# A change to a kernel

A Trainium2 kernel in raw Bass. Each change is traced through the code before it is run; then its result is given, and at the end why.

## The inputs

From the reference program:

~~~python
D_MODEL = 1024
BATCH = 1
SEQ = 512
DEPTH = 2
DEC_BATCH = 8
DEC_SEQ = 1
PAST_LEN = 1024
PAGE_SIZE = 128
N_HEADS = 16
HEAD_DIM = D_MODEL // N_HEADS
N_KV_HEADS = 4
GROUP = N_HEADS // N_KV_HEADS
ROPE_FRACTION = 4
ROPE_THETA = 500000.0
N_IDX_HEADS = 8
IDX_DIM = 64
TOPK_MAX = 256
D_FF = 2816
CONV_W = 3
Q_BLOCK = 128
N_MIXERS = 2
N_A_LAYERS = (DEPTH + 1) // 2
N_B_LAYERS = DEPTH // 2
EPS = 1e-6
FORGET_BIAS_MEAN = 4.0
QKV_COLS = (N_HEADS + 2 * N_KV_HEADS) * HEAD_DIM
IN_A_COLS = QKV_COLS + N_IDX_HEADS * IDX_DIM + IDX_DIM + N_IDX_HEADS
IN_B_COLS = QKV_COLS + N_HEADS
A_SPLITS = (N_HEADS * HEAD_DIM, (N_HEADS + N_KV_HEADS) * HEAD_DIM, QKV_COLS,
            QKV_COLS + N_IDX_HEADS * IDX_DIM, QKV_COLS + N_IDX_HEADS * IDX_DIM + IDX_DIM)
B_SPLITS = (N_HEADS * HEAD_DIM, (N_HEADS + N_KV_HEADS) * HEAD_DIM, QKV_COLS)
kernel_name = 'hybrid_dsa_fox_convffn_adaln_step'
~~~

The reference program's inputs, by name, type and shape:

~~~text
x_prompt: float32 [1, 512, 1024]
x_sample: float32 [8, 1, 1024]
cache_k_a: float32 [1, 80, 128, 4, 64]
cache_v_a: float32 [1, 80, 128, 4, 64]
cache_kidx_a: float32 [1, 80, 128, 64]
cache_k_b: float32 [1, 80, 128, 4, 64]
cache_v_b: float32 [1, 80, 128, 4, 64]
cache_logf_b: float32 [1, 80, 128, 16]
state_conv: float32 [2, 8, 2, 2816]
page_table: int32 [8, 8]
c_prompt: float32 [1, 1024]
c_sample: float32 [8, 1024]
w_ada: float32 [2, 1024, 6144]
b_ada: float32 [2, 6144]
g_mix: float32 [2, 1024]
g_ffn: float32 [2, 1024]
w_in_a: float32 [1, 1024, 2120]
w_o_a: float32 [1, 1024, 1024]
w_in_b: float32 [1, 1024, 1552]
b_f: float32 [1, 16]
w_o_b: float32 [1, 1024, 1024]
w_up: float32 [2, 1024, 5632]
conv_w: float32 [2, 3, 2816]
conv_b: float32 [2, 2816]
w_down: float32 [2, 2816, 1024]
g_final: float32 [1024]
~~~

## The kernel

This version passes the check below. Parts that the changes do not touch are left out, as marked.

~~~python
from contextlib import ExitStack
import numpy as np
import concourse.bass as bass
from concourse import mybir
F32 = mybir.dt.float32
F32R = mybir.dt.float32r
I32 = mybir.dt.int32
ALU = mybir.AluOpType
ACT = mybir.ActivationFunctionType
AX = mybir.AxisListType
ds = bass.ds
P = 128
D = 1024
SEQ = 512
NS = 8
TOK = SEQ + NS
HT = TOK // 2
KC = D // P
NH, NKV, HD = 16, 4, 64
# ... lines 20 to 26 left out
DEPTH = 2
# ... lines 28 to 38 left out
NADA = 6 * D // P
CC = 9
PC = 256
R = 4
HK = 4
# ... lines 44 to 47 left out
K_D8 = K_D16 + 8
K_E16 = K_D8 + 8
K_E8 = K_E16 + 128
# ... lines 51 to 69 stand in the diff
            ("K1", [(s, W) for s in (0, 1)], 4),
            ("V1", [(s, W) for s in (2, 3, 0, 1)], 2),
            ("o1", [(s, W) for s in (2, 3, 0, 1)], 1),
            ("up1h", [(s, W) for s in (2, 3)], 1),
            ("up1", [(s, W) for s in (0, 1, 2, 3)], 5),
# ... lines 75 to 81 stand in the diff
    for name, body, turns in SECTIONS:
        val, per_f, per_v = value[name in GATHERED], [0] * R, [0] * R
        for s, inc in body:
# ... lines 85 to 94 left out
def fill(sec, i, j):
    body, f0, v0, per_f, per_v = RING[sec]
    s = body[j][0]
    nf = sum(1 for t, _ in body[:j] if t == s)
    nv = sum(inc for t, inc in body[:j + 1] if t == s)
    return s, i * per_f[s] + (f0[s] + nf), i * per_v[s] + (v0[s] + nv)
# ... lines 101 to 110 left out
def used(sec, i, j, h=1):
# ... lines 112 to 116 left out
def build(nc, I, O):
    with ExitStack() as ctx:
# ... lines 119 to 121 left out
        def S(name):
            if name not in sems:
                sems[name] = ctx.enter_context(nc.semaphore(name))
            return sems[name]
        ps = ctx.enter_context(nc.psum_tensor("ps", [P, 8, 512], F32))
        def pair(p, rows=P, lo=0):
            return ps[lo:lo + rows, 2 * p:2 * p + 2, 0:HT]
        const = sb("const", [P, K_N])
# ... lines 130 to 142 left out
        hH = sb("hH", [P, KC, TOK], F32R)
        hL = sb("hL", [P, KC, TOK], F32R)
        wH = sb("wH", [P, 2, HK, PC], F32R)
        wL = sb("wL", [P, 2, HK, PC], F32R)
        cT = sb("cT", [P, KC, 32])
        vT = sb("vT", [P, 40])
        badaT = sb("badaT", [P, DEPTH * NADA])
        cwT = sb("cwT", [P, FC, 40])
        cs0 = sb("cs0", [P, DEPTH, FC, NS])
        ada = sb("ada", [P, DEPTH * NADA, CC])
        modA = sb("modA", [P, KC, CC])
        sq = sb("sq", [P, 2, TOK])
        rt = sb("rt", [P, TOK])
        bfb = sb("bfb", [P, NH])
        small = sb("small", [P, 64])
# ... lines 158 to 180 left out
        OT = part(KC * TOK).rearrange("p (k t) -> p k t", k=KC)
# ... lines 182 to 197 left out
        iqT = OT
        ikT = part(TOK)
        sc = raw.rearrange("p b t -> p (b t)")
        sc = sc[:, 0:3 * SEQ].rearrange("p (t c) -> p t c", t=3)
        relu = fm.rearrange("p b t -> p (b t)")[:, 0:3 * SEQ].rearrange("p (b c) -> p b c", b=3)
# ... lines 203 to 241 left out
        def panel_ready(pe, sec, i, j):
            s, _, full = fill(sec, i, j)
            pe.wait_ge(S(full_name(sec, s)), full)
            return s
        def panel_used(ins, s):
            ins.then_inc(S(f"ring_free{s}"), 1)
        def slot_free(sp, sec, i, j):
            s, before, _ = fill(sec, i, j)
            sp.wait_ge(S(f"ring_free{s}"), before)
            return s
        def panel_view(s, cols=PC):
            return ring[:, s, :].rearrange("p (k c) -> p k c", c=PC)[:, :, 0:cols]
# ... lines 254 to 272 left out
        def phase_end(eng, me):
            phase_n[me] += 1
            eng.drain().then_inc(S(f"phase_{me}"), 1)
            for e in ENG:
                if e != me:
                    eng.wait_ge(S(f"phase_{e}"), phase_n[me])
        def settle(dve, n=0):
            dve.memset(scrap[0:1, n:n + 1], 0.0)
        def load_panel(sp, sec, i, j, w, k0, nk, c0, cols=PC):
# ... lines 282 to 287 stand in the diff
        def gather_rows(pool, out, cache, b):
            rows = cache.rearrange("g (u n) c -> (g u) (n c)", n=NPG)
            return pool.indirect_dma_start(out=out, out_offset=None, in_=rows,
                                           in_offset=bass.IndirectOffsetOnAxis(ap=idx[:, b:b + 1], axis=0))
        def gather_logf(pool, b):
            s = fill("logf", 0, 0)[0]
            gather_rows(pool, ring[:, s, b * P:b * P + P], I["cache_logf_b"], b).then_inc(S(full_name("logf", s)), 16)
        @block.sync
        def _(sp):
            sp.dma_start(cload[0:1, :], I["c_prompt"]).then_inc(S("in_vec"), 16)
            sp.dma_start(cload[1:CC, :], I["c_sample"]).then_inc(S("in_vec"), 16)
            sp.dma_start(vrow[0:DEPTH * NADA, :], I["b_ada"].rearrange("l (m p) -> (l m) p", p=P)).then_inc(S("in_vec"), 16)
            for n, g in enumerate(("g_mix", "g_ffn")):
                sp.dma_start(vrow2[16 * n:16 * n + 16, :], I[g].rearrange("l (m p) -> (l m) p", p=P)).then_inc(S("in_vec"), 16)
            sp.dma_start(vrow2[32:40, :], I["g_final"].rearrange("(m p) -> m p", p=P)).then_inc(S("in_vec"), 16)
            sp.dma_start(const[:, :], I["const"]).then_inc(S("in_const"), 16)
            with sp.Fori(0, 2) as i:
                for j in range(4):
                    load_panel(sp, "ada0a", i, j, I["w_ada"][0], 0, KC, (i * 4 + j) * PC)
            wa = I["w_in_a"][0]
# ... lines 308 to 322 stand in the diff
                    load_panel(sp, f"q{l}", i, 0, w_in, 0, KC, i * PC)
                for j in range(4):
# ... lines 325 to 333 stand in the diff
        def split_high(act, sec, i, j, h, nk=HK, cols=PC):
            s, _, full = fill(sec, i, j)
            if h == 0:
                act.wait_ge(S(full_name(sec, s)), full)
            act.wait_ge(S("w_used"), half_no(sec, i, j, h) + 1)
            act.activation(wH[:, h, 0:nk, 0:cols], panel_view(s)[:, HK * h:HK * h + nk, 0:cols], ACT.Copy).then_inc(S("w_hi"), 1)
        def split_low(eng, sec, i, j, h, nk=HK, cols=PC, sem="w_lo"):
            s, _, _ = fill(sec, i, j)
            eng.wait_ge(S("w_hi"), half_no(sec, i, j, h) + 1)
            eng.tensor_tensor(wL[:, h, 0:nk, 0:cols], panel_view(s)[:, HK * h:HK * h + nk, 0:cols],
                              wH[:, h, 0:nk, 0:cols].bitcast(F32), ALU.subtract).then_inc(S(sem), 1)
        def half_ready(pe, sec, i, j, h):
            s, _, _ = fill(sec, i, j)
# ... lines 347 to 403 stand in the diff
            elif n:
                eng.wait_ge(S(f"dn{n // 2 - 1}_free"), 4 + kc + 1)
        def pe_rms(pe, n, tiles=range(KC)):
            x_done(pe, n, 4)
            for kc in tiles:
                pe.wait_ge(S("rms_sq"), n * KC + kc + 1)
                for half in range(2):
                    ins = pe.matmul(ps[:, half, 0:HT], ones[:, :], sq[:, kc % 2, half * HT:half * HT + HT],
                                    start=(kc == 0), stop=(kc == KC - 1))
                ins.then_inc(S("rms_sum"), 1)
        def act_rms(act, n):
            for kc in range(KC):
                if n in NEXT and kc in (2, 6):
                    split_high(act, NEXT[n], 0, 0, kc // 4)
# ... lines 418 to 420 left out
                act.activation(sq[:, kc % 2, :], xT[:, kc, :], ACT.Square).then_inc(S("rms_sq"), 1)
            act.activation(scrap2[0:1, :], epsc[0:1, :], ACT.Sqrt)
            act.wait_ge(S("rms_sum"), n * KC + KC)
            act.activation(v520(rt[:, :]), pair(0), ACT.Sqrt, bias=epsc[:, 0:1], scale=1.0 / D).then_inc(S("rms_rt"), 1)
        def dve_rms(dve, n):
# ... lines 426 to 429 left out
            dve.reciprocal(rt[:, :], rt[:, :]).then_inc(S("rms_ri"), 1)
            dve.wait_ge(S("rms_ri"), n + 1)
        def normed(eng, n, kc):
            eng.tensor_tensor(hT[:, kc, :], xT[:, kc, :], rt[:, :], ALU.mult).then_inc(S("rms_t"), 1)
        def pool_normed(pool, n):
            pool.wait_ge(S("rms_ri"), n + 1)
            for kc in range(KC):
                normed(pool, n, kc)
        def act_mod(act, n, shift):
            for kc in range(KC + 1):
# ... lines 440 to 445 left out
                if kc >= 1:
                    act.wait_ge(S("rms_v"), n * KC + kc)
                    act.wait_ge(S("rms_s"), n * KC + kc)
                    act.activation(hH[:, kc - 1, :], hT[:, kc - 1, :], ACT.Copy).then_inc(S("rms_hi"), 1)
        def pool_mod(pool, n, shift):
            pool.wait_ge(S("rms_mod"), n + 1)
            for kc in range(KC):
                hs = hT[:, kc, SEQ:TOK]
                pool.wait_ge(S("rms_t"), n * KC + kc + 1)
                in_turn(pool, pool.tensor_tensor(hs, hs, modA[:, kc, 1:CC], ALU.mult))
                pool.tensor_tensor(hs, hs, shift[:, kc, 1:CC], ALU.add).then_inc(S("rms_s"), 1)
        def dve_gain(dve, n, scale, gain):
            dve.scalar_tensor_tensor(out=modA[:, :, :], in0=scale, scalar=1.0, in1=gain.unsqueeze(2).to_broadcast([P, KC, CC]),
# ... lines 459 to 465 stand in the diff
                    dve.tensor_tensor(hL[:, kc - 2, :], hT[:, kc - 2, :], hH[:, kc - 2, :].bitcast(F32), ALU.subtract)\
                        .then_inc(S("rms_lo"), 1)
# ... lines 468 to 488 left out
        def pe_head(pe, l):
            tag, sec = f"hd{l}", f"head{l}"
            T = TILES[l]
# ... lines 492 to 518 left out
        def act_head(act, l):
            tag = f"hd{l}"
            T = TILES[l]
            def tok_major(t):
# ... lines 523 to 525 left out
                big, new, c0 = {"k": (ktok, knew, P * (t % 2)), "v": (Vt, vnew, P * (t % 2)),
# ... lines 527 to 529 left out
                act.activation(dst, ps[0:NS, 7, 0:rows], ACT.Copy).then_inc(S(f"{tag}_tok"), 1)
            sec = f"head{l}"
            for t in range(len(T) + 2):
                if t < len(T):
                    pn, m0, rows, _ = T[t]
# ... lines 535 to 537 left out
                    act.wait_ge(S("w_used"), used(sec, 0, pn))
# ... lines 539 to 547 left out
                    act.activation(v520(raw[0:rows, t % 3, :]), pair(t % 2, rows), ACT.Copy).then_inc(S(f"{tag}_raw"), 1)
# ... lines 549 to 554 left out
            for src, new, name in ((ktok, knew, "k"), (Vt, vnew, "v")):
                act.dma_start(O[f"{name}_{x}_p"].rearrange("(t p) c -> p t c", p=P), src).then_inc(S("stores"), 16)
                act.dma_start(O[f"{name}_{x}_s"], new[0:NS, :]).then_inc(S("stores"), 16)
# ... lines 558 to 560 left out
        def dve_head(dve, l):
            tag = f"hd{l}"
            T = TILES[l]
            ch = Chain(dve)
            for t in range(len(T)):
# ... lines 566 to 584 left out
                dve.tensor_tensor(fm[0:rows, t % 3, :], sq[0:rows, 0, :], sq[0:rows, 1, :], ALU.add).then_inc(S(f"{tag}_fm"), 1)
        def pool_head(pool, l):
            tag = f"hd{l}"
            T = TILES[l]
# ... lines 589 to 608 left out
        def pe_score(pe):
            def turn(b):
                s = panel_ready(pe, "kidx", b // 2, b % 2)
# ... lines 612 to 615 left out
            def dots(b):
                pe.wait_ge(S("sk_qz"), b + 1)
                pe.wait_ge(S("sk_evac"), 1 + b * 2 + 2)
                for c in range(2):
                    ins = pe.matmul(ps[:, 6 + c, :], iqz[0:HD, b % 2, :], ikb[0:HD, c * 512:c * 512 + 512], start=False, stop=False)
# ... lines 621 to 640 stand in the diff
            pe.wait_ge(S("sk_rs"), 3)
            pe.wait_ge(S("sk_iwbd"), 1)
# ... lines 643 to 645 left out
        def act_score(act):
            def keys(b):
                if b == 0:
                    act.wait_ge(S("stores"), 16 * STORES[0])
                s, before, _ = fill("kidx", b // 2, b % 2)
                act.wait_ge(S(f"ring_free{s}"), before + 1)
                act.wait_ge(S("sk_dots"), 1 + b)
# ... lines 653 to 666 stand in the diff
                act.activation(by_token(Rsb)[:, 4 * c:4 * c + 4, :], ps[0:64, 6 + c, :].rearrange("p (n k) -> p n k", n=4), ACT.Relu)\
                    .then_inc(S("sk_rs"), 1)
            act.wait_ge(S("sk_new"), 1)
            act.activation(Rsb[:, PAST:PAST + 1], small[0:64, 0:1], ACT.Relu).then_inc(S("sk_rs"), 1)
        def pool_score(pool):
            in_turn(pool, pool.memset(iqz[0:HD, :, 64:P], 0.0))
            pool.tensor_copy(iqall[0:HD, 0:64].rearrange("p (b h) -> p h b", h=NIH), iqT[0:HD, :, SEQ:TOK]).then_inc(S("pl_iq"), 1)
            pool.wait_ge(S("pl_iq"), 1)
            for i in range(4):
                for j in range(2):
                    gather(pool, "kidx", i, j, I["cache_kidx_a"], i * 2 + j, HD)
                for j in range(2):
                    pool.wait_ge(S("sk_dots"), 1 + (i * 2))
                    pool.tensor_tensor(iqz[0:HD, j, 0:64], iqall[0:HD, 0:64], colmask8[:, ds(i * 2 + j, 1), :].rearrange("p o c -> p (o c)"),
                                       ALU.mult).then_inc(S("sk_qz"), 1)
        def dve_score(dve):
# ... lines 683 to 685 left out
            for u in range(3 * NIH):
                qt, h = u // NIH + 1, u % NIH
                w = (qt + 1) * P
                dve.wait_ge(S("sc_relu"), u + 1)
                iw = ikw[:, qt, HD + h:HD + h + 1]
                if h == 0:
                    ins = dve.tensor_scalar(sc[:, qt - 1, 0:w], relu[:, u % 3, 0:w], iw, None, ALU.mult)
                else:
                    ins = dve.scalar_tensor_tensor(out=sc[:, qt - 1, 0:w], in0=relu[:, u % 3, 0:w], scalar=iw,
                                                   in1=sc[:, qt - 1, 0:w], op0=ALU.mult, op1=ALU.add)
                ins.then_inc(S("sc_acc"), 1)
                dve.wait_ge(S("sc_acc"), u + 1)
                if h == NIH - 1:
                    ch.link(dve.tensor_tensor(sc[:, qt - 1, 0:w], sc[:, qt - 1, 0:w], const[:, K_CAU + SEQ - w:K_CAU + SEQ], ALU.add))
            dve.wait_ge(S("sk_iwt"), 1)
            dve.tensor_copy(iwbd[0:64, :], ps[0:64, 2, 0:NS]).then_inc(S("sk_iwbd"), 1)
# ... lines 702 to 707 stand in the diff
        def dve_topk(dve):
            ch = Chain(dve)
# ... lines 710 to 716 stand in the diff
                dve.tensor_scalar(maskP[:, qt, 0:w], sc[:, qt - 1, 0:w], 0.5 * TAKEN, NEG, ALU.is_gt, ALU.mult)
        def act_logf(act):
# ... lines 719 to 724 left out
            act.activation(e, e, ACT.Ln, bias=ones[:, 0:1]).then_inc(S("lf_act"), 1)
# ... lines 726 to 754 left out
        def pe_logf(pe):
            tri = const[:, K_TRI:K_TRI + 896]
            slot, before, _ = fill("logf", 0, 0)
            pe.wait_ge(S(f"ring_free{slot}"), before + 1)
# ... lines 759 to 777 left out
        def pe_qpart(pe, sec, i, n, part):
# ... lines 779 to 788 left out
            if kc == HK - 1:
                if t == 1:
                    ins.then_inc(S("w_used"), 1)
# ... lines 792 to 798 left out
        def pe_units(pe, l, g, n, nxt):
            K = HD + GR
            pe.wait_ge(S("at_q"), n * 2 + 3)
            for u in range(NU + 5):
                if u < NU:
# ... lines 804 to 807 left out
                    pe.matmul(ps[:, u % 2, 0:w], qst[0:K, hh, qt * P:qt * P + P],
                              kaug[0:K, ds(g, 1), 0:w].rearrange("p o t -> p (o t)"), start=True, stop=True).then_inc(S("at_s"), 1)
# ... lines 810 to 841 left out
        def pe_attn(pe, l):
            n0 = l * NKV
# ... lines 844 to 866 left out
        def act_attn(act, l):
            n0 = l * NKV
# ... lines 869 to 905 left out
        def dve_attn(dve, l):
            n0 = l * NKV
# ... lines 908 to 983 left out
        def pool_attn(pool, l):
            for j in range(2):
                gather(pool, f"K{l}", 0, j, I[f"cache_k_{'ab'[l]}"], j, PC)
            for g in range(NKV):
                n, half = g + l * NKV, 64 * (g % 2)
# ... lines 989 to 1047 left out
        def act_samp(act, l):
            with act.Fori(0, 4) as i:
                for j in range(2):
                    b = i * 2 + j
                    slot, before, _ = fill(f"K{l}", i, j)
                    act.wait_ge(S("sp_qk"), 1 + b + 8 * l)
                    for c in range(4):
# ... lines 1055 to 1058 left out
                        act.activation(KT[:, c, 0:512], ps[:, c, :], ACT.Copy).then_inc(S("sp_kt"), 1)
# ... lines 1060 to 1062 left out
            act.activation(ssm[:, 4:5], ssm[:, 0:1], ACT.Exp, bias=ssm[:, 2:3], scale=SCALE).then_inc(S("sp_e"), 1)
            act.wait_ge(S("sp_ptr"), 1 + l)
            act.activation(PTs.rearrange("p (a j) c -> p a (j c)", a=2), ps[:, 0:2, :], ACT.Copy).then_inc(S("sp_pts"), 1)
            act.activation(pnT[0:NS, :], ps[0:NS, 2, 0:P], ACT.Copy).then_inc(S("sp_pts"), 1)
            for h in range(2):
                act.activation(hH[:, HK * h:HK * h + HK, 0:SEQ], OT[:, HK * h:HK * h + HK, 0:SEQ], ACT.Copy).then_inc(S("o_hi"), 1)
        def pool_samp(pool, l):
            K, V = (I[f"cache_{x}_{'ab'[l]}"] for x in "kv")
# ... lines 1071 to 1090 left out
        def o_low(dve, l, n, cols):
            k = slice(0, KC) if n == 2 else slice(HK * n, HK * n + HK)
            dve.wait_ge(S("o_hi"), 3 * l + n + 1)
            dve.tensor_tensor(hL[:, k, cols], OT[:, k, cols], hH[:, k, cols].bitcast(F32), ALU.subtract).then_inc(S("o_lo"), 1)
# ... lines 1095 to 1145 left out
        def act_out(act, l):
            act.activation(hH[:, :, SEQ:TOK], OT[:, :, SEQ:TOK], ACT.Copy).then_inc(S("o_hi"), 1)
# ... lines 1148 to 1150 left out
        def dve_out(dve, l):
            ch = Chain(dve)
            o_low(dve, l, 2, slice(SEQ, TOK))
            for j in range(5):
                if j < 4:
                    for h in range(2):
                        split_low(dve, f"o{l}", 0, j, h)
                if j >= 1:
                    dve.wait_ge(S("w_used"), used(f"o{l}", 0, j - 1))
                    for m in (2 * j - 2, 2 * j - 1):
                        residual(dve, ch.link, l, 2, m, m % 4).then_inc(S(f"o{l}_res"), 1)
                        dve.wait_ge(S(f"o{l}_res"), m + 1)
        def pe_up(pe, l):
# ... lines 1164 to 1172 stand in the diff
                    two(tag, i, q, i * 2 + (1 + q))
            pe.wait_ge(S("up_acv"), 2 + l * FC + FC)
            pe.wait_ge(S("up_bfree"), l * FC + FC + 2)
            pe.wait_ge(S("up_afree"), l * FC + FC + 2)
# ... lines 1177 to 1182 left out
        def act_up(act, l):
            tag = f"up{l}"
            def out(f, t):
# ... lines 1186 to 1189 left out
                act.activation(v520(aS[:, t, 2:2 + TOK]), pair(2 * t), ACT.Copy).then_inc(S("up_afree"), 1)
                act.wait_ge(S("up_afree"), f + (l * FC + 3))
                cw = cwT[:, fr, :].rearrange("p o c -> p (o c)")
                act.activation(cvA[:, t, 0:SEQ], aS[:, t, 0:SEQ], ACT.Identity, scale=cw[:, 20 * l + 16:20 * l + 17],
                               bias=cw[:, 20 * l + 19:20 * l + 20]).then_inc(S("up_c1"), 1)
# ... lines 1195 to 1197 left out
            def two(sec, i, q, k, nxt):
                for h in range(2):
                    split_high(act, sec, i, 2 * q + 1, h)
                act.wait_ge(S("w_used"), used(sec, i, 2 * q))
# ... lines 1202 to 1209 stand in the diff
                two(tag, i, 0, i * 2 + 1, (tag, i, 2))
                two(tag, i, 1, i * 2 + 2, (tag, i + 1, 0))
            act_group(act, l, 0, 0, 0)
            for q in range(NCV):
                n = min(4, FC - 4 * q)
                act.wait_ge(S("up_cvt"), l * NCV + q + 1)
                act.activation(cvrow[0:10, 4 * q * P:(4 * q + n) * P], ps[0:10, 6 + q % 2, 0:n * P], ACT.Copy).then_inc(S("up_cvo"), 1)
# ... lines 1217 to 1219 left out
            act.dma_start(O["conv_s"][l, :, 0, :], I["state_conv"][l, :, 1, :]).then_inc(S("stores"), 16)
        def dve_up(dve, l):
# ... lines 1222 to 1234 left out
            def gates(done, k):
                dve.wait_ge(S("w_used"), done)
# ... lines 1237 to 1254 left out
        def pool_up(pool, l):
            tag = f"up{l}"
            def tile(f, t):
                pool.wait_ge(S("up_c1"), l * FC + f + 1)
                pool.tensor_copy(acv[:, ds(f, 1), :].rearrange("p o c -> p (o c)"), aS[:, t, SEQ:SEQ + 10]).then_inc(S("up_acv"), 1)
# ... lines 1260 to 1282 left out
        def act_group(act, l, i, n, h):
            g0, nk = GROUPS[n][0] + HK * h, halves_of(n)[h][1]
            if i == 0:
                act.wait_ge(S("up_bfree"), l * FC + 2 + g0 + nk)
            act.activation(hH[:, HK * h:HK * h + nk, :], gT[:, g0:g0 + nk, :], ACT.Copy).then_inc(S("g_hi"), 1)
        def dve_group(dve, l, i, n, h):
            g0, nk = GROUPS[n][0] + HK * h, halves_of(n)[h][1]
# ... lines 1290 to 1302 left out
        def dve_down(dve, l):
            tag = f"dn{l}"
            dve_group(dve, l, 0, 0, 0)
            def sums(i, q):
                dve.wait_ge(S("w_used"), used(tag, i, 4 + q))
# ... lines 1308 to 1328 left out
        def _(pe):
# ... lines 1330 to 1347 left out
            pe.wait_ge(S("pr_tab"), 1)
            pe.matmul(ps[:, 1, 256:256 + NS], const[0:NPG, K_E16:K_E16 + P], tablef[:, :], start=True, stop=True).then_inc(S("pr_pages"), 1)
# ... lines 1350 to 1369 stand in the diff
                pe_attn(pe, l)
                phase_end(pe, "pe")
# ... lines 1372 to 1374 left out
                pe_rms(pe, 2 * l + 1, range(HK, KC))
                pe_up(pe, l)
                pe_down(pe, l)
                pe_rms(pe, 2 * l + 2, range(HK, KC))
            phase_end(pe, "pe")
            for n in range(FIN_GROUPS):
                t, half = n // 2, n % 2
# ... lines 1382 to 1391 left out
        def _(act):
            act.dma_start(xload, I["x_prompt"][0].rearrange("(t p) d -> p t d", p=P)).then_inc(S("in_x"), 16)
            act.dma_start(xsload[0:NS, :], I["x_sample"].rearrange("b o d -> (b o) d")).then_inc(S("in_x"), 16)
            for l in range(DEPTH):
                act.dma_start(crow[20 * l:20 * l + 16, :], I["state_conv"][l].rearrange("b w f -> (b w) f")).then_inc(S("in_conv"), 16)
                act.dma_start(crow[20 * l + 16:20 * l + 19, :], I["conv_w"][l]).then_inc(S("in_conv"), 16)
                act.dma_start(crow[20 * l + 19:20 * l + 20, :], I["conv_b"][l:l + 1, :]).then_inc(S("in_conv"), 16)
            act.dma_start(table[:, :], I["page_table"].rearrange("b j -> j b"), allow_slow_non_contiguous=True).then_inc(S("in_table"), 16)
            act.dma_start(bfb[:, :], I["b_f"].partition_broadcast(P)).then_inc(S("in_bf"), 16)
            act.wait_ge(S("pr_vec"), 1)
            act.wait_ge(S("pr_cz"), 1)
            act.activation(cT[:, :, 0:CC], ps[:, 0, 0:KC * CC].rearrange("p (k c) -> p k c", k=KC), ACT.Silu).then_inc(S("pr_silu"), 1)
            act.activation(badaT[:, :], ps[:, 1, 0:96], ACT.Copy)
            act.activation(vT[:, :], ps[:, 1, 96:136], ACT.Copy)
            for kc in range(KC):
                act.wait_ge(S("pr_x"), kc + 1)
                act.activation(xT[:, kc, 0:SEQ], ps[:, 2 + 2 * (kc % 2), :], ACT.Copy).then_inc(S("pr_xe"), 1)
                act.activation(xT[:, kc, SEQ:TOK], ps[:, 3 + 2 * (kc % 2), 0:NS], ACT.Copy).then_inc(S("pr_xe"), 1)
            act.wait_ge(S("pr_cw"), 1)
            for h in range(2):
                act.activation(cwT[:, 11 * h:11 * h + 11, :], ps[:, 6 + h, 0:440].rearrange("p (k c) -> p k c", k=11), ACT.Copy)\
# ... lines 1413 to 1436 stand in the diff
                act_attn(act, l)
                phase_end(act, "act")
# ... lines 1439 to 1442 left out
                act_mod(act, 2 * l + 1, ada[:, base + 3 * KC:base + 4 * KC, :])
# ... lines 1444 to 1451 left out
            for n in range(FIN_GROUPS):
                t, half = n // 2, n % 2
                act.wait_ge(S("fi_t"), n + 1)
                if t < QT:
                    if t >= 2 and half == 0:
                        act.wait_ge(S(f"fi_out{t % 2}"), 16 * (t // 2))
                    act.activation(ytok[:, t % 2, half * 512:half * 512 + 512], ps[:, n % 4, :], ACT.Copy).then_inc(S("fi_y"), 1)
# ... lines 1459 to 1461 left out
                else:
                    act.activation(ysam[0:NS, half * 512:half * 512 + 512], ps[0:NS, n % 4, :], ACT.Copy).then_inc(S("fi_y"), 1)
# ... lines 1464 to 1470 left out
        def _(dve):
# ... lines 1472 to 1475 left out
            dve.memset(cT[:, :, :], 0.0).then_inc(S("pr_cz"), 1)
# ... lines 1477 to 1481 left out
            for l in range(DEPTH):
# ... lines 1483 to 1486 left out
                u = sq[:, 0, 0:FC * NS].rearrange("p (k c) -> p k c", k=FC)
# ... lines 1488 to 1493 left out
            for h in range(2):
                split_low(dve, "head0", 0, 0, h)
# ... lines 1496 to 1505 stand in the diff
                    dve.wait_ge(S("in_bf"), 16)
                dve_head(dve, l)
# ... lines 1508 to 1515 stand in the diff
                dve_attn(dve, l)
                phase_end(dve, "dve")
# ... lines 1518 to 1520 left out
                dve_gain(dve, 2 * l + 1, ada[:, base + 4 * KC:base + 5 * KC, :], vT[:, 16 + 8 * l:24 + 8 * l])
# ... lines 1522 to 1531 left out
        def _(pool):
# ... lines 1533 to 1539 left out
            pool_normed(pool, 0)
            phase_end(pool, "pool")
# ... lines 1542 to 1549 stand in the diff
                else:
                    in_turn(pool, pool.memset(kaug[64:68, :, 0:SEQ], 0.0))
                pool.dma_start(qst[HD:HD + GR, :, 0:SEQ], I["hsel"]).then_inc(S("in_hsel"), 16)
                pool.wait_ge(S("in_hsel"), 16 * (l + 1))
                pool_mod(pool, 2 * l, ada[:, base:base + KC, :])
# ... lines 1555 to 1557 left out
                    for b in range(NS):
                        gather_logf(pool, b)
# ... lines 1560 to 1566 stand in the diff
                pool_samp(pool, l)
                phase_end(pool, "pool")
                for t in range(2):
                    pool.memset(aS[:, t, 0:2], 0.0)
                pool_mod(pool, 2 * l + 1, ada[:, base + 3 * KC:base + 4 * KC, :])
# ... lines 1572 to 1574 left out
def _constants():
# ... lines 1576 to 1578 left out
    half = HD // 4 // 2
# ... lines 1580 to 1614 left out
def kernel(**inputs):
# ... lines 1616 to 1618 left out
    arrays, I, O = {}, {}, {}
    def give(name, a):
        a = np.ascontiguousarray(a)
        arrays[f"in_{name}"] = a
        I[name] = nc.dram_tensor(f"in_{name}", a.shape, mybir.dt.from_np(a.dtype), kind="ExternalInput").ap()
# ... lines 1624 to 1628 left out
    const, hsel = _constants()
    give("const", const)
    give("hsel", hsel)
    for name, shape, _ in _OUTS:
        O[name] = nc.dram_tensor(f"out_{name}", shape, F32, kind="ExternalOutput").ap()
# ... lines 1634 to 1636 left out
~~~

## The check

Each version is built for the chip and then run in the instruction-level simulator with its race detector on. The run must end, and the outputs must be finite and agree with the reference within bounds. A version can fail by a data race, a semaphore race, a deadlock, NaN or inf, wrong values, a read of memory that it has not written, or a refusal by the build. The simulator fills memory that was never written with NaN and refuses most reads of bytes that still belong to an earlier tile. The race detector takes semaphore waits and drains, with what follows from them, as order. Queue order serves between TensorE's matmuls and transposes, except in the row-tile case below; on another engine it does not order a compute instruction's write after an earlier compute instruction's read, whatever the distance. It also counts as data races, when nothing orders them, two engines on one PSUM bank and 32-partition quadrant, reads included; two matmuls from different row tiles of one tiling mode into one bank and quadrant; and two Pool instructions in which different Q7 cores both read or both write the same 16 partitions, the cores being counted from each operand's start partition. A wait on an engine's compute instruction covers its earlier compute instructions. Most reads of SBUF or PSUM bytes last written under another tensor's name are refused, padding included.

## Change 1, to the kernel above

~~~diff
--- before.py
+++ after.py
@@ -51,19 +51,22 @@
 K_B16 = K_E8 + 64
 K_SUM = K_B16 + 1
 K_N = K_SUM + CC
+NSC = 18
+NUP = 8 + NSC
 W = 16
 SECTIONS = [("ada0a", [(s, W) for s in (0, 1, 2, 3)], 2),
             ("head0", [(s, W) for s in (0, 1, 2, 3, 0)], 1),
             ("kidx", [(s, W) for s in (1, 2)], 4),
-            ("ada0b", [(s, W) for s in (3, 0, 1, 2)], 4),
+            ("ada0b", [(s, W) for s in (3, 0)], NSC // 2),
             ("q0", [(3, W)], 4),
             ("K0", [(s, W) for s in (1, 2)], 4),
             ("V0", [(s, W) for s in (3, 0, 1, 2)], 2),
             ("o0", [(s, W) for s in (3, 0, 1, 2)], 1),
             ("up0h", [(s, W) for s in (3, 0)], 1),
-            ("up0", [(s, W) for s in (1, 2, 3, 0)], 5),
-            ("dn0", [(s, W) for s in (1, 2, 3, 0, 1, 2)], 2),
-            ("ada1", [(s, W) for s in (3, 0, 1, 2)], 6),
+            ("ada1h", [(s, W) for s in (1, 2)], 1),
+            ("up0", [(s, W) for s in (3, 0, 3, 0)], 5),
+            ("ada1", [(s, W) for s in (1, 2, 1, 2)], 5),
+            ("dn0", [(s, W) for s in (3, 0, 1, 2, 3, 0)], 2),
             ("head1", [(s, W) for s in (3, 0, 1)], 1),
             ("logf", [(2, W * NS)], 1),
             ("q1", [(3, W)], 4),
@@ -75,7 +78,7 @@
             ("dn1", [(s, W) for s in (0, 1, 2, 3, 0, 1)], 2)]
 GROUPS = [(0, FC - 16), (FC - 16, 8), (FC - 8, 8)]
 GATHERED = ("kidx", "K0", "V0", "logf", "K1", "V1")
-DIRECT = ("ada0a", "ada0b", "ada1")
+DIRECT = ("ada0a", "ada0b", "ada1h", "ada1")
 def _ring_counts():
     fills, out = [1] * R, {}
     value = {True: [0] * R, False: [0] * R}
@@ -282,6 +285,8 @@
             s = slot_free(sp, sec, i, j)
             src = w.rearrange("(k p) c -> p k c", p=P)[:, k0:k0 + nk, ds(c0, cols)]
             sp.dma_start(panel_view(s, cols)[:, 0:nk, :], src).then_inc(S(f"ring_full{s}"), 16)
+        def load_ada(sp, sec, i, j, n):
+            load_panel(sp, sec, i, j, I["w_ada"][n // (NADA // 2)], 0, KC, n % (NADA // 2) * PC)
         def gather(pool, sec, i, j, cache, b, cols):
             s = slot_free(pool, sec, i, j)
             gather_rows(pool, ring[:, s, 0:NPG * cols], cache, b).then_inc(S(full_name(sec, s)), 16)
@@ -308,15 +313,11 @@
             IQ0, IK0 = QKV, QKV + NIH * HD
             for j, (c0, cols) in enumerate(((NH * HD, PC), (NH * HD + PC, PC), (IK0, 72), (IQ0, PC), (IQ0 + PC, PC))):
                 load_panel(sp, "head0", 0, j, wa, 0, KC, c0, cols)
-            with sp.Fori(0, 4) as i:
-                for j in range(4):
-                    load_panel(sp, "ada0b", i, j, I["w_ada"][0], 0, KC, (i * 4 + j) * PC + 2 * D)
+            for x in range(NSC):
+                load_ada(sp, "ada0b", x // 2, x % 2, 8 + x)
             for l in range(DEPTH):
                 w_in = wa if l == 0 else I["w_in_b"][0]
                 if l == 1:
-                    with sp.Fori(0, 6) as i:
-                        for j in range(4):
-                            load_panel(sp, "ada1", i, j, I["w_ada"][1], 0, KC, (i * 4 + j) * PC)
                     for j, (c0, cols) in enumerate(((NH * HD, PC), (NH * HD + PC, PC), (QKV, NH))):
                         load_panel(sp, "head1", 0, j, w_in, 0, KC, c0, cols)
                 with sp.Fori(0, NKV) as i:
@@ -325,9 +326,15 @@
                     load_panel(sp, f"o{l}", 0, j, I[f"w_o_{'ab'[l]}"][0], 0, KC, j * PC)
                 for j in range(2):
                     load_panel(sp, f"up{l}h", 0, j, I["w_up"][l], 0, KC, j * FF)
+                if l == 0:
+                    for j in range(2):
+                        load_ada(sp, "ada1h", 0, j, NUP + j)
                 with sp.Fori(0, 5) as i:
                     for j in range(4):
                         load_panel(sp, f"up{l}", i, j, I["w_up"][l], 0, KC, (i * 2 + (1 + j // 2)) * PC + (j % 2) * FF)
+                        if l == 0 and j % 2 == 1:
+                            for x in range(j - 1, j + 1):
+                                load_panel(sp, "ada1", i, x, I["w_ada"][1], 0, KC, (i * 4 + (NUP + 2 + x - NADA // 2)) * PC)
                 with sp.Fori(0, 2) as i:
                     for j in range(6):
                         load_panel(sp, f"dn{l}", i, j, I["w_down"][l], *GROUPS[j // 2], (i * 2 + j % 2) * PC)
@@ -347,57 +354,62 @@
             pe.wait_ge(S("w_lo"), half_no(sec, i, j, h) + 1)
             if h == 1:
                 pe.sem_inc(S(f"ring_free{s}"), 1)
+        def mm_tile(pe, h, t, p, k0, nk, first, last, wait=None):
+            for kc in range(nk):
+                if wait is not None:
+                    wait(k0 + kc)
+                for n, (w, mov) in enumerate(((wH, hH), (wH, hL), (wL, hH))):
+                    for half in range(2):
+                        ins = pe.matmul(ps[:, 2 * p + half, 0:HT], w[:, h, kc, t * P:t * P + P],
+                                        mov[:, k0 + kc, half * HT:half * HT + HT],
+                                        start=(first and kc == 0 and n == 0), stop=(last and kc == nk - 1 and n == 2))
+            return ins
         def mm_half(pe, h, pairs, k0, nk, first, last, wait=None):
             for t, p in enumerate(pairs):
-                for kc in range(nk):
-                    if wait is not None and t == 0:
-                        wait(k0 + kc)
-                    for n, (w, mov) in enumerate(((wH, hH), (wH, hL), (wL, hH))):
-                        for half in range(2):
-                            ins = pe.matmul(ps[:, 2 * p + half, 0:HT], w[:, h, kc, t * P:t * P + P],
-                                            mov[:, k0 + kc, half * HT:half * HT + HT],
-                                            start=(first and kc == 0 and n == 0), stop=(last and kc == nk - 1 and n == 2))
+                ins = mm_tile(pe, h, t, p, k0, nk, first, last, wait if t == 0 else None)
             ins.then_inc(S("w_used"), 1)
         def mm_panel(pe, sec, i, j, pairs, wait=None):
             for h in range(2):
                 half_ready(pe, sec, i, j, h)
                 mm_half(pe, h, pairs, HK * h, HK, h == 0, h == 1, wait)
-        def ada_panel(pe, sec, n, x):
-            s = panel_ready(pe, sec, x // 4, x % 4)
+        def ada_panel(pe, sec, i, j, bank):
+            s = panel_ready(pe, sec, i, j)
             for kc in range(KC):
                 q = 32 * (kc % 4)
-                ins = pe.matmul(ps[q:q + 32, n % 4, 0:PC], cT[:, kc, :], panel_view(s)[:, kc, :], start=(kc < 4), stop=(kc >= 4))
+                ins = pe.matmul(ps[q:q + 32, bank, 0:PC], cT[:, kc, :], panel_view(s)[:, kc, :], start=(kc < 4), stop=(kc >= 4))
             panel_used(ins, s)
-        def ada_turn(pe, n):
+        def ada_turn(pe, n, x, bank, c0=0):
             pe.wait_ge(S("ad_row"), n + 1)
             for m in range(2):
-                ins = pe.matmul(ps[:, 4 + n % 4, CC * m:CC * m + CC], sq[:, n % 2, m * P:m * P + P], const[:, K_SUM:K_SUM + CC],
-                                start=True, stop=True)
+                c = c0 + CC * m
+                ins = pe.matmul(ps[:, bank, c:c + CC], sq[:, x % 2, m * P:m * P + P], const[:, K_SUM:K_SUM + CC], start=True, stop=True)
             ins.then_inc(S("ad_turn"), 1)
-        def pe_ada(pe, sec, panels, n0):
-            for x in range(panels + 1):
-                if x < panels:
-                    ada_panel(pe, sec, n0 + x, x)
-                if x >= 1:
-                    ada_turn(pe, n0 + x - 1)
-        def ada_row(act, sec, n, x):
-            s, before, _ = fill(sec, x // 4, x % 4)
+        def ada_row(act, sec, i, j, x, bank):
+            s, before, _ = fill(sec, i, j)
             act.wait_ge(S(f"ring_free{s}"), before + 1)
-            if n >= 2:
-                act.wait_ge(S("ad_turn"), n - 1)
-            act.activation(sq[:, n % 2, 0:PC], ps[:, n % 4, 0:PC], ACT.Copy).then_inc(S("ad_row"), 1)
-        def ada_result(act, n):
+            act.activation(sq[:, x % 2, 0:PC], ps[:, bank, 0:PC], ACT.Copy).then_inc(S("ad_row"), 1)
+        def ada_result(act, n, bank, c0=0):
             act.wait_ge(S("ad_turn"), n + 1)
             for m in range(2):
-                mt = 2 * n + m
-                act.activation(ada[:, mt, :], ps[:, 4 + n % 4, CC * m:CC * m + CC], ACT.Identity, bias=badaT[:, mt:mt + 1])
-        def act_ada(act, sec, panels, n0):
-            for x in range(panels + 1):
-                if x < panels:
-                    ada_row(act, sec, n0 + x, x)
-                if x >= 1:
-                    ada_result(act, n0 + x - 1)
-        NEXT = {1: "up0h", 3: "up1h"}
+                mt, c = n * 2 + m, c0 + CC * m
+                ins = act.activation(ada[:, ds(mt, 1), :].rearrange("p o c -> p (o c)"), ps[:, bank, c:c + CC], ACT.Identity,
+                                     bias=badaT[:, ds(mt, 1)])
+            ins.then_inc(S("ad_out"), 1)
+        def pe_ada(pe):
+            for n in range(9):
+                if n < 8:
+                    ada_panel(pe, "ada0a", n // 4, n % 4, n % 4)
+                if n >= 1:
+                    ada_turn(pe, n - 1, n - 1, 4 + (n - 1) % 4)
+        def act_ada(act):
+            for n in range(9):
+                if n < 8:
+                    if n >= 2:
+                        act.wait_ge(S("ad_turn"), n - 1)
+                    ada_row(act, "ada0a", n // 4, n % 4, n, n % 4)
+                if n >= 1:
+                    ada_result(act, n - 1, 4 + (n - 1) % 4)
+        NEXT = {1: "up0h", 2: "head1", 3: "up1h"}
         def x_done(eng, n, kc):
             if n % 2 == 1:
                 eng.wait_ge(S(f"o{n // 2}_res"), kc + 1)
@@ -459,7 +471,7 @@
                                      op0=ALU.add, op1=ALU.mult).then_inc(S("rms_mod"), 1)
         def dve_mod(dve, n):
             for kc in range(KC + 2):
-                if n % 2 == 1 and kc < KC:
+                if n and kc < KC:
                     normed(dve, n, kc)
                 if kc >= 2:
                     dve.wait_ge(S("rms_hi"), n * KC + kc - 1)
@@ -621,20 +633,30 @@
                 ins.then_inc(S("sk_dots"), 1)
             for c in range(2):
                 pe.matmul(ps[:, 6 + c, :], zeros[0:HD, :], const[0:HD, 0:512], start=True, stop=False)
+            def modulation(x):
+                if x >= 1:
+                    pe.wait_ge(S("ad_out"), 8 + x - 1)
+                    ada_turn(pe, 8 + x - 1, x - 1, 3)
+                if x < NSC:
+                    ada_panel(pe, "ada0b", x // 2, x % 2, 5)
             for u in range(3 * NIH):
                 qt, h = u // NIH + 1, u % NIH
-                if u >= 4:
-                    pe.wait_ge(S("sc_relu"), u - 3)
-                pe.matmul(ps[:, u % 4, 0:(qt + 1) * P], iqT[0:HD, h, qt * P:qt * P + P], ikT[0:HD, 0:(qt + 1) * P],
+                if u >= 3:
+                    pe.wait_ge(S("sc_relu"), u - 2)
+                pe.matmul(ps[:, u % 3, 0:(qt + 1) * P], iqT[0:HD, h, qt * P:qt * P + P], ikT[0:HD, 0:(qt + 1) * P],
                           start=True, stop=True).then_inc(S("sc_dot"), 1)
+                if u % 4:
+                    modulation(3 * (u // 4) + u % 4 - 1)
                 if u % 3 == 1:
                     turn(u // 3)
                 if u % 3 == 2 and u >= 3:
                     dots(u // 3 - 1)
+            modulation(NSC)
             dots(NS - 1)
             for c in range(2):
                 pe.matmul(ps[:, 6 + c, :], zeros[0:HD, :], const[0:HD, 0:512], start=False, stop=True)
             pe.wait_ge(S("sc_relu"), 3 * NIH)
+            pe.wait_ge(S("ad_out"), 8 + NSC)
             pe.matmul(ps[0:64, 3, 0:NS], iqall[0:HD, 0:64], ikT[0:HD, SEQ:TOK], start=True, stop=True).then_inc(S("sk_all"), 1)
             pe.wait_ge(S("sk_iwx"), 1)
             pe.transpose(ps[0:64, 2, 0:NS], iwx[0:NS, :], ident[0:NS, 0:NS]).then_inc(S("sk_iwt"), 1)
@@ -653,14 +675,22 @@
                 for c in range(2):
                     act.activation(ikb[0:HD, :].rearrange("p (n e t) -> p n e t", e=2, t=P)[:, :, c, :],
                                    ps[64 * c:64 * c + 64, 4, :].rearrange("p (n t) -> p n t", t=P), ACT.Copy).then_inc(S("sk_evac"), 1)
+            def modulation(x):
+                if x >= 1:
+                    ada_result(act, 8 + x - 1, 3)
+                if x < NSC:
+                    ada_row(act, "ada0b", x // 2, x % 2, x, 5)
             for u in range(3 * NIH):
                 w = (u // NIH + 2) * P
                 act.wait_ge(S("sc_dot"), u + 1)
                 if u >= 3:
                     act.wait_ge(S("sc_acc"), u - 2)
-                act.activation(relu[:, u % 3, 0:w], ps[:, u % 4, 0:w], ACT.Relu).then_inc(S("sc_relu"), 1)
+                act.activation(relu[:, u % 3, 0:w], ps[:, u % 3, 0:w], ACT.Relu).then_inc(S("sc_relu"), 1)
+                if u % 4:
+                    modulation(3 * (u // 4) + u % 4 - 1)
                 if u % 3 == 2:
                     keys(u // 3)
+            modulation(NSC)
             act.wait_ge(S("sk_all"), 1)
             act.wait_ge(S("sc_acc"), 3 * NIH)
             for c in range(2):
@@ -702,6 +732,7 @@
             dve.wait_ge(S("sk_all"), 1)
             dve.tensor_tensor_reduce(small[0:64, 8:16], ps[0:64, 3, 0:NS], diag8, 1.0, 0.0, ALU.mult, ALU.add, small[0:64, 0:1])\
                 .then_inc(S("sk_new"), 1)
+            dve_topk(dve)
             dve.wait_ge(S("sk_score"), 1)
             dve.tensor_copy(scs[0:NS, 0:PAST].rearrange("p (a c) -> p a c", a=2), ps[0:NS, 0:2, :])
             ch.link(dve.tensor_copy(scs[0:NS, PAST:PAST + 1], ps[0:NS, 2, 16:17]))
@@ -710,7 +741,7 @@
             dve.tensor_copy(maskP[:, 0, 0:P], const[:, K_CAU + SEQ - P:K_CAU + SEQ])
             for qt in range(1, QT):
                 w = (qt + 1) * P
-                scores, m8 = sc[:, qt - 1, 0:w], small[:, 0:8]
+                scores, m8 = sc[:, qt - 1, 0:w], small[:, 16:24]
                 for n in range(NSEL_P // 8):
                     ch.link(dve.max(m8, scores))
                     ch.link(dve.match_replace(scores, m8, scores, TAKEN))
@@ -1164,9 +1195,24 @@
             tag = f"up{l}"
             def two(sec, i, q, k, wait=None):
                 pe.wait_ge(S("up_afree"), k * 2 + (l * FC + 2))
+                if l == 0:
+                    pe.wait_ge(S("ad_out"), k * 2 + NUP)
                 mm_panel(pe, sec, i, 2 * q, (0, 2), wait)
                 pe.wait_ge(S("up_bfree"), k * 2 + (l * FC + 2))
-                mm_panel(pe, sec, i, 2 * q + 1, (1, 3))
+                if l == 1:
+                    mm_panel(pe, sec, i, 2 * q + 1, (1, 3))
+                    return
+                asec = "ada1h" if sec == "up0h" else "ada1"
+                half_ready(pe, sec, i, 2 * q + 1, 0)
+                mm_half(pe, 0, (1, 3), 0, HK, True, False)
+                pe.wait_ge(S("up_afree"), k * 2 + 4)
+                for x in range(2):
+                    ada_panel(pe, asec, i, 2 * q + x, x)
+                half_ready(pe, sec, i, 2 * q + 1, 1)
+                mm_tile(pe, 1, 0, 1, HK, HK, False, True)
+                for x in range(2):
+                    ada_turn(pe, k * 2 + (NUP + x), x, 4, 2 * CC * x)
+                mm_tile(pe, 1, 1, 3, HK, HK, False, True).then_inc(S("w_used"), 1)
             two(f"{tag}h", 0, 0, 0, split_input(pe, 2 * l + 1))
             with pe.Fori(0, 5) as i:
                 for q in range(2):
@@ -1202,8 +1248,14 @@
                 for t in range(2):
                     out(k * 2 + t, t)
                 split_high(act, *nxt, 0)
+                if l == 0:
+                    for x in range(2):
+                        ada_row(act, "ada1h" if sec == "up0h" else "ada1", i, 2 * q + x, x, x)
                 for t in range(2):
                     silu(k * 2 + t, t)
+                if l == 0:
+                    for x in range(2):
+                        ada_result(act, k * 2 + (NUP + x), 4, 2 * CC * x)
                 split_high(act, *nxt, 1)
             two(f"{tag}h", 0, 0, 0, (tag, 0, 0))
             with act.Fori(0, 5) as i:
@@ -1350,20 +1402,16 @@
             phase_end(pe, "pe")
             pe_rms(pe, 0)
             pe.wait_ge(S("rms_rt"), 1)
-            pe_ada(pe, "ada0a", 8, 0)
+            pe_ada(pe)
             phase_end(pe, "pe")
             for l in range(DEPTH):
                 if l == 1:
                     pe.wait_ge(S("rms_rt"), 3)
                     pe.wait_ge(S("dn0_free"), 4 + KC)
-                    pe_ada(pe, "ada1", 24, 24)
-                    phase_end(pe, "pe")
                 pe_head(pe, l)
                 phase_end(pe, "pe")
                 if l == 0:
                     pe_score(pe)
-                    phase_end(pe, "pe")
-                    pe_ada(pe, "ada0b", 16, 8)
                 else:
                     pe_logf(pe)
                 phase_end(pe, "pe")
@@ -1413,24 +1461,17 @@
                     .then_inc(S("pr_cwe"), 1)
             phase_end(act, "act")
             act_rms(act, 0)
-            act_ada(act, "ada0a", 8, 0)
+            act_ada(act)
             for h in range(2):
                 split_high(act, "head0", 0, 0, h)
             phase_end(act, "act")
             for l in range(DEPTH):
                 base = l * NADA
-                if l == 1:
-                    act_ada(act, "ada1", 24, 24)
-                    for h in range(2):
-                        split_high(act, "head1", 0, 0, h)
-                    phase_end(act, "act")
                 act_mod(act, 2 * l, ada[:, base:base + KC, :])
                 act_head(act, l)
                 phase_end(act, "act")
                 if l == 0:
                     act_score(act)
-                    phase_end(act, "act")
-                    act_ada(act, "ada0b", 16, 8)
                 else:
                     act_logf(act)
                 phase_end(act, "act")
@@ -1496,10 +1537,6 @@
             phase_end(dve, "dve")
             for l in range(DEPTH):
                 base = l * NADA
-                if l == 1:
-                    for h in range(2):
-                        split_low(dve, "head1", 0, 0, h)
-                    phase_end(dve, "dve")
                 dve_gain(dve, 2 * l, ada[:, base + KC:base + 2 * KC, :], vT[:, 8 * l:8 * l + 8])
                 dve_mod(dve, 2 * l)
                 if l == 1:
@@ -1508,8 +1545,6 @@
                 phase_end(dve, "dve")
                 if l == 0:
                     dve_score(dve)
-                    phase_end(dve, "dve")
-                    dve_topk(dve)
                 else:
                     dve_logf(dve)
                 phase_end(dve, "dve")
@@ -1542,8 +1577,7 @@
             for l in range(DEPTH):
                 base = l * NADA
                 if l == 1:
-                    pool_normed(pool, 2)
-                    phase_end(pool, "pool")
+                    pool.wait_ge(S("rms_ri"), 3)
                 in_turn(pool, pool.memset(Qall[:, :, :], 0.0))
                 if l == 1:
                     in_turn(pool, pool.memset(lf[:, :, :], 0.0))
@@ -1560,7 +1594,6 @@
                 phase_end(pool, "pool")
                 if l == 0:
                     pool_score(pool)
-                    phase_end(pool, "pool")
                 phase_end(pool, "pool")
                 pool_attn(pool, l)
                 phase_end(pool, "pool")
~~~

### Trace

1. Hunks in order.
- `NSC = 18`, `NUP = 26`. `SECTIONS`: `ada0b` takes slots 3, 0 for 9 turns; `ada1h` is new on slots 1, 2; `up0` takes 3, 0, 3, 0; `ada1` takes 1, 2, 1, 2 for 5 turns; `dn0` starts at 3.
- `DIRECT` gains `ada1h`.
- `load_ada`, and the SP loads of `ada0b`, `ada1h`, `ada1` in new places.
- `mm_tile` is split from `mm_half`; the `ada_*` helpers take a bank; new semaphore `ad_out`; `ada` and `badaT` are indexed with `ds`; `NEXT` gains `2: "head1"`.
- `dve_mod`: `normed` runs on DVE for n = 2 as well.
- `pe_score`, `act_score`: scores use banks `u % 3`; modulation uses banks 5 and 3 and `sq`.
- `dve_score` calls `dve_topk`; `m8` moves to `small[:, 16:24]`.
- `pe_up`, `act_up`: modulation in banks 0, 1, 4 and `sq` for l = 0.
- Main blocks: two `phase_end` calls go on each engine, with the `head1` splits on ACT and DVE and `pool_normed(pool, 2)`.

2. Coverage. `ada0a` gives n = 0..7, `ada0b` 8..25, `ada1h` 26, 27, `ada1` 28..47: 48 panels, 96 columns of `ada`. In `load_ada`, n = 24 gives layer 1, column 0. The `ada1` column is `i*4 + 4 + x`: 4 at the first fill, 23 at the last. PE's n is `k*2 + 26 + x` with k = 2i + 1 + q, which for fill j = 2q + x is 4i + 28 + j. Both sides agree. `modulation` arguments: u = 1, 2, 3 give 0, 1, 2; u = 13 gives 9; u = 23 gives 17; then 18.

3. Ring order on SP. Can interleaving block the queue? `ada0b` and `kidx` use disjoint slots. In `up0`, SP issues j = 0, 1, two `ada1` panels, j = 2, 3, two more. PE frees slots 3, 0 in `half_ready(h=1)` and 1, 2 in `ada_panel`. Each `slot_free` waits on a use that needs only earlier loads, so no cycle forms. `dn0` ends on slot 2 at its fourth fill and on 0 at its sixth; `head1` takes 3, 0, 1, and `fill` computes the counts.

4. Score phase, bank 3. `ada_turn(8+x-1)` follows `wait_ge(ad_out, 8+x-1)`, which covers the result n−1, the previous ACT read of bank 3. At x = 1 the wait is 8, met by `ada0a`. The `sk_all` matmul waits `ad_out >= 26`. Closed.

5. Bank 5 and `sq`. `ada_panel(x)` overwrites bank 5 after `ada_turn(x-1)`, whose `wait_ge(ad_row, 8+x)` covers row x−1. ACT's `ada_row(x)` waits `ring_free >= before + 1`, raised by the panel's last matmul. It writes `sq[:, x % 2]`, last read by turn x−2; `ada_result` waited `ad_turn` for turn x−1 just before. Whether `turn(b)` also uses bank 5 lies in lines 612 to 615, left out; the printed `keys` reads bank 4 only. Banks 0 to 2: PE waits `sc_relu >= u - 2`, which is the read of u−3. All printed accesses are ordered.

6. Cycle in the score phase? ACT at u = 2 needs `ad_turn >= 9`, issued by PE at u = 2 after `ad_row >= 9`, which ACT gave at u = 1. PE at u = 3 needs `sc_relu >= 1` and `ad_out >= 9`, both from ACT's u ≤ 2. The chain always points backwards.

7. `dve_topk` inside the score phase. It reads `sc` after `ch.link` on the causal add. `m8` avoids `small[0:64, 0:1]`, which ACT reads after `sk_new`, and the reduce output `8:16`. `sc` aliases `raw` and `relu` aliases `fm`, so `match_replace` does not touch ACT's buffers. The alias of `maskP` is in lines left out.

8. Up phase, banks 0 and 1. The pairs (0, 2) fill banks 0, 1, 4, 5. ACT's `out` copies `pair(2 * t)` and raises `up_afree`, which starts from 2 by the wait `k*2 + 2`. PE waits `up_afree >= k*2 + 4`: 4 at k = 0, 24 at k = 10, covering both copies. Then `ada_panel` writes banks 0, 1 and `ada_turn` writes bank 4, columns 0..17 and 18..35. The open groups sit in banks 2, 3, 6, 7, so no `start=True` clears their written-bits.

9. Bank 4 while ACT reads it. PE issues turn x = 0, then turn x = 1, each raising `ad_turn`. ACT runs `ada_result(x=0)` after `wait_ge(ad_turn, n + 1)` with n = 26 at k = 0, so the wait is 27. That covers turn 0 only. Is PE's turn 1, a write of bank 4 on all 128 partitions, ordered before ACT's read of `ps[:, 4, 0:9]`? The Trainium skill, PSUM — Partial Sum Buffer, states that two engines on one bank and quadrant collide even at disjoint columns. So an indirect order is needed, through the two `silu` calls that precede `ada_result`.

10. `silu` reads the b pairs (1, 3). Its body is in lines 1195 to 1197, left out. The printed lines fix what signal exists for the two pairs together: the first increment after the last matmuls of both is `mm_tile(pe, 1, 1, 3, ...).then_inc(S("w_used"), 1)`, issued after both turns, and `mm_tile(pe, 1, 0, 1, ...)` carries none. `two` in `act_up` waits only `used(sec, i, 2 * q)`, the a panel. If `silu` reads PSUM, it must wait for that last `w_used`, directly or through DVE's `gates`, and this covers both turns, as the check lets a wait cover an engine's earlier instructions.

11. Which pair does `silu` gate? `up_bfree` releases pairs (1, 3), and `act_group` waits `up_bfree` before reading `gT`, which suggests DVE's `gates(done, k)` is the reader of the b pairs: it waits `w_used >= done` and produces `gT`. ACT's `out` feeds the convolution `cvA` from the a pairs, so `silu` acts on the convolved a value in SBUF, before the product with b. Step 10's premise therefore does not hold: `silu` depends on `up_c1` and the DVE convolution, and `gates` depends on `silu`, not the reverse.

12. Other waits on ACT before `ada_result(x=0)`. `split_high(*nxt, 0)` waits `w_used` for the h = 0 half of the b panel, before the turns. `ada_row` waits `ring_free`, also before. DVE's `split_low` of the next panel precedes nothing on PE after the turns. `out` of the following k comes later. On the printed lines no wait covers turn 1 before the first read of bank 4. PE's turn 1 waited `ad_row >= 28`, which precedes that read. The PE write of columns 18..35 and the ACT read of columns 0..8 are unordered both ways: a bank conflict by the check's rule, at k = 0.

13. Remaining places. The next a matmuls wait `ad_out >= k*2 + 26`, 28 at k = 1, covering rows and results. `sq` was last read by `pe_rms` matmuls, covered by `rms_sum`. The removed DVE `split_low("head1")` needs a `NEXT` branch in `dve_rms`, lines 426 to 429, left out; `NEXT` is shared. `normed` on DVE keeps `rms_t` counts. `bias=badaT[:, ds(mt, 1)]` takes a register offset inside `Fori`; on its legality the Trainium skill does not say.

14. Weighing. Counts, ring and score phase close. The bank 4 access of steps 9 to 12 stays open on every k; an unseen wait in `silu` tied to the last `w_used` would close it. A build refusal of the dynamic bias would come earlier but has no printed support. The forecast is a data race on PSUM bank 4.

Verdict before the run: it fails with a data race (chance of passing: 36 in 100).

### Result

The version failed with a data race.

~~~text
PsumBankConflict: PSUM bank conflict (core 0): Activation READ(ps) and the earlier PE WRITE(ps) both use PSUM bank 4, partitions 0-31, and nothing orders them: the earlier instruction is PE instruction #2549 and engine Activation is only synchronized with PE instructions through #2547.
Prior Instruction I-3089 :  PE Matmult out=[dt.float32@ps_set+2075:[[4096, 128], [1, 9]]] in=[dt.float32@const_set+2913:[[2922, 128], [1, 9]], dt.float32@sq_set+648:[[1040, 128], [1, 128]]] start_tensor_calc=True stop_tensor_calc=True tile_size=(128, 128) tile_position=(0, 0)  update:S[ad_turn]++1
Current Instruction I-9206 : ACT Activation wait:S[ad_turn]>=27 out=[dt.float32@ada_set+468:[[864, 128], [1, 9]]] in=[dt.float32@ps_set+2048:[[4096, 128], [1, 9]], dt.float32@badaT_set+52:[[96, 128], [1, 1]], 1, 0] func=ActivationFunctionType.Identity 
~~~

## Trying a fix

Steps 9 and 12 found this. At k = 0 ACT's `S[ad_turn]>=27` covers PE #2547, turn 0; #2549, the write at `ps_set+2075` (2048 + 18 + 9), ends turn 1. ACT must await both bank 4 turns, 28, before its first read.

~~~diff
--- before.py
+++ after.py
@@ -1255,4 +1255,5 @@
                     silu(k * 2 + t, t)
                 if l == 0:
+                    act.wait_ge(S("ad_turn"), k * 2 + (NUP + 2))
                     for x in range(2):
                         ada_result(act, k * 2 + (NUP + x), 4, 2 * CC * x)
~~~

The wait is 28 at k = 0 and 48 at k = 10, exactly the count after turn 1. Both `ada_row` calls stand earlier on ACT, so PE can reach that turn without a cycle. The next a panel waits `ad_out` for both results. The score phase keeps one turn in bank 3 at a time. The remaining risk is the later handover to layer 1, where `NEXT` and `normed` replace removed phases and left-out lines decide. Chance of passing: 77 in 100.

The patched version passed the check.

The pass confirms that the added wait closes the race; the patched version was not run on a chip. It cures the fault by ordering both turns before the first read, and gives up overlap between `ada_result` for x = 0 and turn 1. "ACT must await both bank 4 turns" is too strong: giving turn 1 bank 5, free after `up_afree >= k * 2 + 4`, would also separate the accesses.

## Why change 1 failed

The deciding rule is in the check and in the Trainium skill, PSUM — Partial Sum Buffer: two engines may not use one bank and quadrant unordered, even at disjoint columns. Before the change, consecutive turns used `4 + n % 4`, so they landed in different banks.

A chip would be harmed whenever the accesses overlap, with `PSUM_COLLISION`, status 1004 and possibly wrong reads (not run).

The trace in hindsight. Steps 9 and 12 decided it, with the right pair, bank and wait value.

Step 10's "`silu` reads the b pairs (1, 3)" was a guess about left-out lines, withdrawn in step 11 by another inference. The message settles the doubt that matters: `silu` brings ACT no wait on the last `w_used`.

Step 12's "`split_low` of the next panel precedes nothing on PE after the turns" is false: `half_ready` waits `w_lo` before that panel's matmuls, which follow the turns. This does not order the first read after turn 1.

Steps 5, 7 and 13 rested partly on left-out lines. The patched version keeps those parts and `badaT[:, ds(mt, 1)]`, which settles them for the build and simulator only.

To carry over. When a change packs two matmul results into different columns of one PSUM bank, check that every write to that bank and quadrant is ordered before or after each read of it, not only the write to the columns read. Either the reader waits for the later write, or the later write waits for the read.
